# A change to a kernel

A Trainium2 kernel in Tile. Each change is traced through the code before it is run; then its result is given, and at the end why.

## The inputs

From the reference program:

~~~python
D_MODEL = 1024
BATCH = 1
SEQ = 256
DEPTH = 2
PLE_DIM = 256
HEAD_DIM = 128
MIX_WIDTH = D_MODEL
N_HEADS_A = MIX_WIDTH // (2 * HEAD_DIM)
A_QK_DIM = HEAD_DIM // 2
A_V_DIM = HEAD_DIM
N_HEADS_B = MIX_WIDTH // (2 * HEAD_DIM)
N_HEADS_C = MIX_WIDTH // HEAD_DIM
ROPE_THETA = 500000.0
ROPE_FRACTION = 4
QBLK = 128
DILATED_PATTERNS = ((128, 1), (512, 4), (2048, 16))
FORGET_BIAS_INIT = 2.0
RMS_EPS = 1e-6
N_EVEN = (DEPTH + 1) // 2
N_ODD = DEPTH // 2
A_QK_WIDTH = N_HEADS_A * 2 * A_QK_DIM
A_V_WIDTH = N_HEADS_A * A_V_DIM
B_WIDTH = N_HEADS_B * HEAD_DIM
EVEN_IN = 2 * A_QK_WIDTH + A_V_WIDTH + 3 * B_WIDTH + N_HEADS_B + MIX_WIDTH
ODD_IN = 4 * MIX_WIDTH
GRID_W = 64
CTX_LEN = 256
HEAD_DIM_2 = 64
A_HEADS = (D_MODEL // HEAD_DIM_2) // 2
A_KV_HEADS = 2
A_WIDTH = A_HEADS * HEAD_DIM_2
B_HEADS = (D_MODEL // HEAD_DIM_2) // 2
B_WIDTH_2 = B_HEADS * HEAD_DIM_2
DECAY_LORA = 64
ICLR_LORA = 64
GATE_LORA = 128
C_HEADS = D_MODEL // HEAD_DIM_2
C_KV_HEADS = 4
def setup_inputs(seed=0):
    out = dict(first_inputs(seed))
    for name, value in second_inputs(seed + 1).items():
        if name != "x":
            out[name + "_2"] = value
    return out
def setup_inputs(seed=0):
    import zlib
    import numpy as np
    out = dict(_drawn_inputs(seed))
    spreads = {}
    factors = {'norm_g': 4.308,
     'b_forget': 64.0,
     'qn_a': 8.0,
     'kn_a': 8.0,
     'qn_b': 8.0,
     'kn_b': 8.0,
     'lam_q1': 8.0,
     'lam_q2': 2.767,
     'subln_g': 8.0,
     'qn_c': 8.0,
     'kn_c': 8.0,
     'b_mod_2': 11.476,
     'q_gain_2': 64.0,
     'k_gain_2': 64.0,
     'rwkv_w2_2': 5.659,
     'rwkv_a0_2': 3.381,
     'rwkv_a2_2': 2.744,
     'rwkv_k_k_2': 64.0,
     'rwkv_k_a_2': 59.576,
     'rwkv_gn_w_2': 64.0,
     'rwkv_gn_b_2': 64.0,
     'sink_2': 177.449,
     'ctx_2': 5.187,
     'c_ctx_2': 5.608,
     'ffn_in_2': 4.73,
     'ffn_out_2': 4.756,
     'rwkv_r_k_2': 8.0,
     'odd_w_in_2': 8.0,
     'odd_w_out_2': 8.0}
    for name, (base, spread) in spreads.items():
        noise = np.random.default_rng([zlib.crc32(name.encode()), seed]).standard_normal(out[name].shape)
        drawn = base * np.exp(spread * noise) if base else spread * noise
        out[name] = __import__('jax').numpy.asarray(drawn.astype(out[name].dtype))
    for name, factor in factors.items():
        out[name] = (out[name] * factor).astype(out[name].dtype)
    return out
~~~

## The kernel

This version passes the check below. Parts that the changes do not touch are left out, as marked.

~~~python
import functools
import itertools
import math
from contextlib import ExitStack
import numpy as np
import concourse.bass as bass
import concourse.tile as tile
from concourse import mybir
from concourse._compat import with_exitstack
F32 = mybir.dt.float32
F32R = mybir.dt.float32r
AF = mybir.ActivationFunctionType
ALU = mybir.AluOpType
AX = mybir.AxisListType
PSUM = bass.MemoryType.PSUM
NEG = -1.0e30
# ... lines 17 to 23 stand in the diff
RW = 2
PRE = 1
WARM = 0
EN = 3
KT = 0
KB = 3
KS = 2
ORDER = (0, 0, 1) * 40
# ... lines 32 to 41 left out
def kernel_body(ctx: ExitStack, tc: tile.TileContext, A: dict, out: bass.AP, taps=None):
    nc = tc.nc
    V, S, E = nc.vector, nc.scalar, nc.tensor
    taps = taps or {}
    cpool = ctx.enter_context(tc.tile_pool(name="cpool", bufs=1))
    sm = ctx.enter_context(tc.tile_pool(name="sm", bufs=3))
    uid = [0]
    def nm(s):
        uid[0] += 1
        return f"{s}_{uid[0]}"
    psum, pstack = {}, []
    def open_psum(**conf):
        cm = tc.tile_pool(name=nm("pp"), bufs=1, space=PSUM)
        pool = cm.__enter__()
        pstack.append(cm)
        for tag, n in conf.items():
            psum[tag] = (pool, n)
    def close_psum():
        pstack.pop().__exit__(None, None, None)
    def pst(tag):
        pool, n = psum[tag]
        return pool.tile([128, 512], F32, tag=tag, name=nm(tag), bufs=n)
# ... lines 64 to 66 left out
    def const(name, pool=cpool, tag=None, queue=nc.sync):
        src = A[name]
        t = pool.tile(list(src.shape), F32, tag=tag or name, name=nm(name))
        queue.dma_start(out=t, in_=src)
        return t
# ... lines 72 to 78 left out
        V.tensor_tensor(out=lo, in0=src, in1=r32(hi), op=ALU.subtract)
    def wraw(src):
        raw = wpool[1].tile([128, 1024], F32, tag="wraw", name=nm("raw"), bufs=4)
        nc.sync.dma_start(out=raw[:, :src.shape[-1]], in_=src)
        return raw
    def wload(src, whole=False, raw=None):
        n = src.shape[-1]
        wp = wpool[1]
        raw = wraw(src) if raw is None else raw
        hi = wp.tile([128, 1024], F32R, tag="whi", name=nm("whi"), bufs=3)
# ... lines 89 to 92 left out
        E.matmul(out=ps, lhsT=ah, rhs=bh, start=first, stop=False)
        E.matmul(out=ps, lhsT=ah, rhs=bl, start=False, stop=False)
        E.matmul(out=ps, lhsT=al, rhs=bh, start=False, stop=last)
    def tt(o, a, b, op):
        V.tensor_tensor(out=o, in0=a, in1=b, op=op)
    def ts(o, a, s1, s2=None, op0=ALU.mult, op1=ALU.add):
        if s2 is None:
            V.tensor_scalar(out=o, in0=a, scalar1=s1, scalar2=None, op0=op0)
        else:
            V.tensor_scalar(out=o, in0=a, scalar1=s1, scalar2=s2, op0=op0, op1=op1)
    def stt(o, a, s, b, op0, op1):
        V.scalar_tensor_tensor(out=o, in0=a, scalar=s, in1=b, op0=op0, op1=op1)
# ... lines 105 to 109 left out
        V.reciprocal(out=r, in_=s)
# ... lines 111 to 117 left out
    def bc(ap, n):
        return ap.unsqueeze(2).to_broadcast([ap.shape[0], ap.shape[1], n])
# ... lines 120 to 133 left out
    def open_half(i, width=512):
# ... lines 135 to 138 left out
        for lst, tag in ((xh, "xh"), (xl, "xl")):
            t = pool.tile([128, 4, width], F32R, tag=tag, name=nm(tag))
            xb[i].append(t)
# ... lines 142 to 144 left out
    def close_half(i):
        halves.pop(i).__exit__(None, None, None)
    wpool = [None] * 5
    def open_w():
        wpool[0] = tc.tile_pool(name=nm("wp"), bufs=1, side="right")
        wpool[1] = wpool[0].__enter__()
    def close_w():
        wpool[0].__exit__(None, None, None)
    def open_wm(bufs=4):
        wpool[4] = bufs
        wpool[2] = tc.tile_pool(name=nm("wm"), bufs=1, side="right")
        wpool[3] = wpool[2].__enter__()
    def close_wm():
        wpool[2].__exit__(None, None, None)
# ... lines 159 to 162 left out
    raws = []
    for k in range(0, 8, 2):
        nc.sync.dma_start(out=xres[:, k:k + 2, 0:256], in_=A["xT"][:, k:k + 2])
        if len(raws) < RW:
            raws.append(wraw(A["w_in_even"][4, k // 2]))
# ... lines 168 to 173 stand in the diff
            E.transpose(ps[:, j * 128:(j + 1) * 128], s, ident)
        copy(dst, ps[:, :len(srcs) * 128])
    def acopy(d, s):
        S.copy(out=d, in_=s)
    def vcopy(d, s):
        V.tensor_copy(out=d, in_=s)
    def sumsq(wk, cols):
        n = cols.stop - cols.start
        acc = wk.tile([128, n], F32, tag="acc", name=nm("acc"), bufs=2)
        for k in range(8):
            if k == 0:
                S.activation(out=acc[:, :n], in_=xres[:, 0, cols], func=AF.Square)
            else:
                sq = wk.tile([128, n], F32, tag="sq", name=nm("sq"), bufs=2)
                S.activation(out=sq[:, :n], in_=xres[:, k, cols], func=AF.Square)
                tt(acc[:, :n], acc[:, :n], sq[:, :n], ALU.add)
        ps = pst("sc")
        for t in range(n // 128):
            E.matmul(out=ps[:, t:t + 1], lhsT=acc[:, t * 128:(t + 1) * 128], rhs=ones[:, 0:1], start=True, stop=True)
# ... lines 193 to 236 stand in the diff
    rate = list(FT)
    def fill(n=1):
        for _ in range(n):
            next(stream[0], None)
    def weave(*gens):
        live = [[iter(g), n] for g, n in gens]
# ... lines 243 to 248 left out
    def merge(order, *gens):
        for i in order:
            next(gens[i], None)
            yield
        for g in gens:
            yield from g
    def drain():
        for _ in stream[0]:
            pass
    def rope_tables(pool, half):
        dim = half * 2
        inv = const(f"inv{half}", pool)
        posi = pool.tile([128, 2], mybir.dt.int32, tag="posi", name=nm("posi"))
        nc.sync.dma_start(out=posi, in_=A["positions"])
        pos = pool.tile([128, 2], F32, tag="pos", name=nm("pos"))
        vcopy(pos, posi)
        res = []
        for t in range(2):
            ang = pool.tile([128, half], F32, tag=f"ang{half}", name=nm("ang"), bufs=2)
            ts(ang, inv, pos[:, t:t + 1])
            both = []
            for shift, add in ((0.25, math.pi / 2), (0.0, 0.0)):
                n = pool.tile([128, half], F32, tag=f"rn{half}", name=nm("rn"), bufs=2)
                r = pool.tile([128, half], F32, tag=f"rr{half}", name=nm("rr"), bufs=2)
                ts(n, ang, 1.0 / (2 * math.pi), shift)
                ts(n, n, 12582912.0, op0=ALU.add)
                ts(n, n, 12582912.0, op0=ALU.subtract)
# ... lines 276 to 284 left out
                o = pool.tile([128, half], F32, tag=f"sc{half}{add > 0}", name=nm("sc"), bufs=2)
# ... lines 286 to 289 left out
    def gain_tables(pool, gain, cs, half):
        d = gain.shape[-1]
        res = []
        for t in range(2):
            cos, sin = cs[t]
            C = pool.tile([128, d], F32, tag=nm("C"), name=nm("C"))
# ... lines 296 to 329 left out
    def qk_heads(wk, ps, rstd, G, rope, gain, post, dst):
# ... lines 331 to 336 left out
        ss, rs = small(G, "ss"), small(G, "rs")
        V.tensor_reduce(out=ss, in_=sq.rearrange("p (g d) -> p g d", g=G), axis=AX.X, op=ALU.add)
# ... lines 339 to 343 left out
        if rope is not None:
            C, Z = rope
# ... lines 346 to 390 left out
        V.tensor_tensor_reduce(out=s[:, :n], in0=ps, in1=bias, scale=-1.0, scalar=3.0e38, op0=ALU.add, op1=ALU.min, accum_out=m)
        S.activation(out=p[:, :n], in_=s[:, :n], func=AF.Exp, bias=m, scale=-1.0, accum_out=z)
        return p, z
    def pv(wk, p, n, vt, c, o):
        nk = n // 128
        pt = wk.tile([128, 256], F32, tag="pt", name=nm("pt"), bufs=3)
        ps = pst("tr")
# ... lines 398 to 404 left out
    def even_layer(l):
        with tc.tile_pool(name=nm("ev"), bufs=1) as pk, tc.tile_pool(name=nm("evw"), bufs=2) as wk:
# ... lines 407 to 535 left out
    def odd_layer(l):
        with tc.tile_pool(name=nm("od"), bufs=1) as pk, tc.tile_pool(name=nm("odw"), bufs=2) as wk:
# ... lines 538 to 576 left out
    def ple(l, en=None):
        with tc.tile_pool(name=nm("pl"), bufs=1) as pk, tc.tile_pool(name=nm("plw"), bufs=2) as wk:
# ... lines 579 to 608 left out
    class Entry:
        def __init__(self, l, i, T, tags=("sc", "sc", "sc", "sc"), ahead=True):
# ... lines 611 to 613 left out
            self.acc = self.tile("acc", 512)
# ... lines 615 to 621 left out
        def tile(self, tag, n, bufs=1):
            return (self.left or self.wk).tile([128, n], F32, tag=tag, name=nm(tag), bufs=bufs)
        def raw(self, k, vs):
# ... lines 625 to 650 left out
        def spread(self, copy=True, t0=0, n=None):
# ... lines 652 to 657 left out
            if copy:
                self.rb = self.tile("rbs", 512)
                acopy(self.rb[:, :self.T], ps[:, :self.T])
        def norm(self, k):
            m, i, T = mods[self.l], self.i, self.T
            x, y = self.tile("nx", 512, 2), self.tile("ny", 512, 2)
            tt(x[:, :T], xres[:, k, :T], (self.ps if k < EN else self.rb)[:, :T], ALU.mult)
            for v in range(T // 256):
                c = slice(v * 256, v * 256 + 256)
                S.activation(out=y[:, c], in_=x[:, c], func=AF.Identity, scale=m[:, i + 1, k, v:v + 1], bias=m[:, i, k, v:v + 1])
            split(xh[k][:, :T], xl[k][:, :T], y[:, :T])
        def norm_half(self, k, v):
            m, i, c = mods[self.l], self.i, slice(v * 256, v * 256 + 256)
            y, b = self.tile("ny", 256, 3), m[:, i, k, v:v + 1]
            stt(y, xres[:, k, c], m[:, i + 1, k, v:v + 1], self.ps[:, 0:256], ALU.mult, ALU.mult)
            S.activation(out=xh[k][:, c], in_=y, func=AF.Identity, bias=b)
            stt(xl[k][:, c], y, b, r32(xh[k][:, c]), ALU.add, ALU.subtract)
        def products(self, ws):
            T = self.T
            pss = [pst("mm")[:, :T] for _ in ws]
            for k in range(8):
                f = slice(k * 128, (k + 1) * 128)
                for ps, (hi, lo, raw) in zip(pss, ws):
# ... lines 681 to 683 left out
                if k == KB:
                    ps = pst(self.tags[1])
                    for n, w in enumerate(ws):
                        for g in range(8):
                            a = g % 4 * 32
                            E.matmul(out=ps[a:a + 32, n * 128:(n + 1) * 128], lhsT=self.bz[:, g], rhs=w[2][:, g * 128:(g + 1) * 128],
                                     start=g < 4, stop=g > 3)
                    row = self.tile("row", 384)
                    acopy(row[:, :128 * len(ws)], ps[:, :128 * len(ws)])
                if k == KS:
                    self.spread()
            ps = pst(self.tags[3])
            for n in range(len(ws)):
                E.matmul(out=ps[:, 2 * n:2 * n + 2], lhsT=row[:, n * 128:(n + 1) * 128], rhs=msel[:, 0:2], start=True, stop=True)
            self.add = small(6, "bs")
            vcopy(self.add[:, :2 * len(ws)], ps[:, :2 * len(ws)])
# ... lines 700 to 707 stand in the diff
    ple(0)
    tap("h2", xres[:, :, 0:256])
    odd_layer(1)
    tap("h3", xres[:, :, 0:256])
    drain()
    for k in range(8):
        nc.sync.dma_start(out=xres[:, k, 256:512], in_=A["ctxT"][:, k])
# ... lines 715 to 718 left out
    def resid(l, i, T):
        m = mods[l]
        def ev(k, ps):
            for v in range(T // 256):
                c = slice(v * 256, v * 256 + 256)
                stt(xres[:, k, c], ps[:, c], m[:, i, k, v:v + 1], xres[:, k, c], ALU.mult, ALU.add)
        return ev
    def also(ev, en, n=8):
        def both(k, ps):
# ... lines 728 to 730 left out
            elif not en.ahead:
                en.square(k, slice(0, en.T))
            elif k < n:
                en.raw(k, tuple(range(en.T // 256)))
            if en.store is not None:
                nc.sync.dma_start(out=en.store[:, k], in_=xres[:, k])
# ... lines 737 to 742 stand in the diff
                if part == 0:
                    cm = tc.tile_pool(name=nm("ffe"), bufs=1)
                    en.left = cm.__enter__()
                    ws = [wload(A["ffn_in"][l, s, u // 2, u % 2], True) for u in range(2 if T == 512 else 3)]
# ... lines 747 to 753 left out
                    for v in range(T // 256):
                        c = slice(v * 256, v * 256 + 256)
                        S.activation(out=g[:, c], in_=g[:, c], func=AF.Silu, bias=en.add[:, v:v + 1])
                        stt(g[:, c], up[:, c], en.add[:, 2 + v:3 + v], g[:, c], ALU.add, ALU.mult)
# ... lines 758 to 764 left out
                for j in range(1 - min(part, 1), nf):
                    pss = []
                    first = gate1 if part == 0 and j == 1 else None
                    for u in range(2):
                        if u == 0 and first is not None:
                            continue
                        hi, lo = wload(A["ffn_in"][l, s, f0 + j, u])
                        fill(fills[2])
                        ps = pst("mm")
                        for k in range(8):
                            w = slice(k * 128, (k + 1) * 128)
                            mm3(ps[:, :T], hi[:, w], lo[:, w], xh[k][:, :T], xl[k][:, :T], k == 0, k == 7)
                        pss.append(ps)
# ... lines 778 to 785 left out
                if part == 2 and nxt:
                    drain()
# ... lines 788 to 794 left out
    def head_norm(wk, x, G, post):
        sq = wk.tile([128, 512], F32, tag="qsq", name=nm("qsq"), bufs=1)
        S.activation(out=sq[:, :G * 64], in_=x, func=AF.Square)
        ss, rs = small(G, "ss"), small(G, "rs")
        V.tensor_reduce(out=ss, in_=sq[:, :G * 64].rearrange("p (g d) -> p g d", g=G), axis=AX.X, op=ALU.add)
# ... lines 800 to 812 left out
    def gqa(get, units, store, sink=None, mask=None, tags=("sc", "tr", "po")):
        for q, kv, nk, qS, K, vt in units:
            N = nk * 128
            if True:
                den, nmx, rz = (small(4, c) for c in ("den", "nmx", "rz"))
                pt = get("gpt")[:, :4 * N].rearrange("p (j a q) -> p j a q", j=nk, a=4)
# ... lines 819 to 873 left out
    def halves_of(wk, y, G, dup, dst):
# ... lines 875 to 885 left out
        for i in range(0, n, 4):
            transpose4(dst[:, i:i + 4], [r32(yy[:, i + j].rearrange("p a d -> p (a d)")) for j in range(4)],
                       lambda o, s: (acopy if i else vcopy)(o, s.rearrange("p (j t) -> p j t", j=4)))
    def even_mixer(l, en):
        T = 512
        close_psum()
        with tc.tile_pool(name=nm("em"), bufs=1) as pk, tc.tile_pool(name=nm("rf"), bufs=2) as fp, \
                tc.tile_pool(name=nm("emd"), bufs=1, space=bass.MemoryType.DRAM) as dp:
            open_psum(fr=1, wm=1)
            open_psum(mm=3, sc=1, tr=1, gg=1)
            def dram(name, *shape):
                return dp.tile([128, *shape], F32, tag=name, name=name)
            D = dict(q=dram("qd", 4, 8, 128), k=dram("kd", 4, 512), vv=dram("vvd", 4, 128), o=dram("oTd", 8, 512), g=dram("gd", 4, 512), x=en.store, f=dram("fd", 12, 512), lo=dram("lod", 3, 512), v=dram("vd", 4, 512))
            rc = const("rcols", pk)
            C = {n: const(n, pk) for n in ("rwkv_w2", "rwkv_a2", "rtri", "gmask", "tmask", "eye2", "sgn")}
            a0 = const("rwkv_a0", pk)
            C["ha0"] = pk.tile([128, 2, 4], F32, tag="ha0", name="ha0")
            ts(C["ha0"], a0, 0.5)
            C["kah"] = pk.tile([128, 2, 4], F32, tag="kah", name="kah")
            ts(C["kah"][:, 0], rc[:, 1], 0.5)
            ts(C["kah"][:, 1], rc[:, 1], -0.5, 1.0)
            bon = pk.tile([128, 4, 8], F32, tag="bon", name="bon")
            order = []
            for i, (t0, t1) in enumerate(((2, 3), (0, 1))):
                order += [dict(d=d, t=t, u=u, i=i) for u, (d, t) in enumerate(((0, t0), (1, t1), (0, t1), (1, t0)))]
            dq = [dp.tile([64, 1040], F32, tag=f"dq{n}", name=nm("dq")) for n in range(NS)]
            dy = [dp.tile([64, 1040], F32, tag=f"dy{n}", name=nm("dy")) for n in range(NS)]
# ... lines 913 to 919 stand in the diff
            ts(c0, c0, -1.0, 1.0)
            def shift(j, x, f):
                S.activation(out=f, in_=x, func=AF.Copy, scale=c0[:, j:j + 1])
                f2, x2 = f.rearrange("p (s t) -> p s t", s=2), x.rearrange("p (s t) -> p s t", s=2)
                stt(f2[:, :, 1:256], x2[:, :, 0:255], mu[:, 0, j:j + 1], f2[:, :, 1:256], ALU.mult, ALU.add)
                stt(f2[:, :, 0:255], x2[:, :, 1:256], mu[:, 1, j:j + 1], f2[:, :, 0:255], ALU.mult, ALU.add)
                return f
            def low(j, f):
                if j != 1:
                    S.activation(out=f, in_=f, func=AF.Tanh if j == 0 else AF.Sigmoid)
                nc.sync.dma_start(out=D["lo"][:, j], in_=f)
            with tc.tile_pool(name=nm("emn"), bufs=1) as wk:
                en.left = wk
                pss = en.products([wload(A["even_r"][12 + j], True) for j in range(2)])
                for k in range(EN):
                    en.norm(k)
                for j in range(2):
                    z, f = en.tile("fu", 512), en.tile("fg", 512, 2)
                    tt(z, pss[j], en.rb, ALU.mult)
                    for v in range(2):
                        c = slice(v * 256, v * 256 + 256)
                        ts(z[:, c], z[:, c], en.add[:, 2 * j + v:2 * j + v + 1], op0=ALU.add)
# ... lines 942 to 944 left out
                pre = {14: wload(A["even_r"][14]), 4: wload(A["even_r"][4])} if GA[0][0] == "l" else {}
                prek = [wload(A["even_kv"][g]) for g in range(2)] if GA[0][0] == "k" else ()
                preq = [wload(A["even_q"][0])] if GA[1][0] == "q" else ()
            en.close()
            close_wm()
            close_x()
            held = [tc.tile_pool(name=nm("ru"), bufs=2), tc.tile_pool(name=nm("rs"), bufs=1)]
            C["up"], C["us"] = [held[0].__enter__(), None], held[1].__enter__()
            with tc.tile_pool(name=nm("ga"), bufs=1) as ga, tc.tile_pool(name=nm("emw"), bufs=2) as wk:
                zt = ga.tile([128, 260], F32, tag="zt", name="zt")
                V.memset(zt, 0.0)
# ... lines 956 to 976 left out
                def do_k(_):
                    pss = proj_tok(A["even_kv"], 4, 256, 4, pre=prek)
                    for t in range(4):
# ... lines 980 to 983 left out
                        rs = head_norm(wk, x, 2, None)
# ... lines 985 to 993 left out
                def do_q(_):
                    pss = proj_tok(A["even_q"], 4, pre=preq)
                    for t in range(4):
# ... lines 997 to 999 left out
                        rs = head_norm(wk, x, 8, 0.125)
# ... lines 1001 to 1009 left out
                def shifted(j):
                    hi, lo = pre.pop(j, None) or wload(A["even_r"][j])
                    ps = pst("mm")
                    for k in range(8):
                        w = slice(k * 128, (k + 1) * 128)
# ... lines 1015 to 1018 left out
                def do_r(f):
# ... lines 1020 to 1024 left out
                    stt(rk, rf, rc[:, 2, f:f + 1], kf, ALU.mult, ALU.mult)
                    ps = pst("fr")
                    for i, x in enumerate((sq, rk)):
                        for t in range(4):
                            c = 8 * i + 2 * t
                            E.matmul(out=ps[:, c:c + 2], lhsT=x[:, t * 128:(t + 1) * 128], rhs=hsel, start=True, stop=True)
                    vcopy(bon[:, :, 2 * f:2 * f + 2], ps[:, 8:16].rearrange("p (t a) -> p t a", t=4))
                    rs = small(8, "kkrs")
                    rsq(rs, ps[:, 0:8], 1.0, 1e-6, tag="kk")
                    ps = pst("fr")
                    for t in range(4):
                        rb = wk.tile([128, 2, 64], F32, tag="rb", name=nm("rb"))
                        vcopy(rb, bc(rs[:, 2 * t:2 * t + 2], 64))
                        E.matmul(out=ps[:, t * 128:(t + 1) * 128], lhsT=rb.rearrange("p a b -> p (a b)"), rhs=ident, start=True, stop=True)
                    kk = wk.tile([128, 512], F32, tag="kk", name=nm("kk"), bufs=1)
                    stt(kk, kf, rc[:, 0, f:f + 1], ps, ALU.mult, ALU.mult)
                    for i, x in enumerate((rf, kf, kk)):
                        nc.sync.dma_start(out=D["f"][:, 4 * i + f], in_=x)
                units = [rwkv_in(fp, C, D, un) for un in order]
# ... lines 1044 to 1047 left out
                def solve(u):
                    rwkv_solve(C, order[u])
                def do_v(f):
                    vf = shifted(8 + f)
                    stage(D["v"][:, :, f * 128:(f + 1) * 128], 4, [vf[:, t * 128:(t + 1) * 128] for t in range(4)])
# ... lines 1053 to 1059 stand in the diff
            close_half(0)
            open_psum(gg=1, m=2, y=1, sc=1, tr=1)
            rwkv(C, D, order, (front, back, solve), bon, yac)
            for cm in reversed(held):
                cm.__exit__(None, None, None)
            return mixed(l, D, yac)
    def rwkv(C, D, order, stages, bon, yac):
        front, back, solve = stages
        with tc.tile_pool(name=nm("rk"), bufs=1) as pk:
            eye2 = C["eye2"]
            C["lw"] = []
            for n in range(2):
                C["lw"].append([pk.tile([128, 4, 4, 64], F32, tag=f"lw{n}{ch}", name=nm("lw")) for ch in range(2)])
# ... lines 1073 to 1075 left out
            for n in range(2):
                x = pk.tile([128, 2, 2, 4, 64], F32, tag=f"si{n}", name=nm("si"))
                nc.gpsimd.memset(x, 0.0)
                for par in range(2):
                    hb = half(1 - par)
# ... lines 1081 to 1090 stand in the diff
                def steps(p):
                    tiles = ((2, 3), (0, 1))[p // 2]
                    z = {(un["d"], un["t"]): un["z"] for un in order[4 * (p // 2):2 * p + 2]}
                    for n in (0, 1) if p % 2 == 0 else (2, 3):
                        yield from rwkv_step(n, tiles, z, si, yac)
                ahead = 2
                for n in range(8 + ahead):
# ... lines 1098 to 1103 left out
                    if n >= ahead:
                        u = n - ahead
                        for _ in rwkv_maps(C, D, order[u]):
                            fill(rate[3])
                            next(side, None)
                        if u % 2:
                            for _ in steps(u // 2):
                                fill(rate[4])
                            if u == 3:
                                side = itertools.chain(*(g for t in (2, 3) for g in (gates(D, bon, tm, t), readout(D, tm, t, yac[:, t % 2], True))),
# ... lines 1114 to 1121 stand in the diff
        open_psum(**MAIN)
        open_half(0)
        open_half(1)
        open_w()
        open_x()
        open_wm()
        with tc.tile_pool(name=nm("ro"), bufs=2) as wk:
            def operand(j, c):
                o = wk.tile([128, 512], F32, tag="orel", name=nm("orel"))
                nc.sync.dma_start(out=o[:, c], in_=D["o"][:, j, c])
                split(xh[j][:, c], xl[j][:, c], o[:, c])
            side = []
            for t in (0, 1):
                tm = {n: wk.tile([128, 512], F32, tag="ro" + n, name=nm("ro")) for n in ("G", "H", "y2")}
                for i, n in enumerate("GH"):
                    nc.sync.dma_start(out=tm[n], in_=D["g"][:, 2 * t + i])
                side.append(readout(D, tm, t, yac[:, t], False))
            for j in range(4):
                operand(j, slice(0, 512))
            side = itertools.chain(*side)
            def ahead(m):
                nc.sync.dma_start(out=xres[:, m], in_=D["x"][:, m])
                next(side, None)
                if m >= 4:
                    operand(m, slice(256, 512))
            out_proj(A["even_out"], 4, xh, xl, resid(l, 5, 512), ahead)
            for _ in side:
                pass
            for t in (0, 1):
                def cp(_, s, t=t):
                    for j in range(4):
                        k, tk = 4 + j, slice(t * 128, (t + 1) * 128)
# ... lines 1154 to 1156 left out
            out_proj(A["even_out"], 4, xh[4:], xl[4:], also(resid(l, 5, 512), en, 4), k0=4)
            for k in range(4, 8):
                en.raw(k, (0, 1))
# ... lines 1160 to 1165 left out
    def gates(D, bon, tm, t):
        G, H = tm["G"], tm["H"]
# ... lines 1168 to 1174 left out
        ps = pst("fr")
        E.matmul(out=ps, lhsT=tm["gl"][:, tok], rhs=tm["g2"], start=True, stop=True)
# ... lines 1177 to 1182 left out
    def readout(D, tm, t, y, turn):
        y2 = tm["y2"]
        yg, y2g = (a.rearrange("p (h d) -> p h d", h=8) for a in (y, y2))
        s1, s2, mean, rs = (small(8, c) for c in ("gm", "gv", "gu", "gr"))
        V.tensor_reduce(out=s1, in_=yg, axis=AX.X, op=ALU.add)
# ... lines 1188 to 1191 left out
        V.tensor_reduce(out=s2, in_=y2g, axis=AX.X, op=ALU.add)
# ... lines 1193 to 1202 left out
    def even_attention(D, pool, tags):
        def get(tag):
            n, b = (512, 2) if tag == "gp" else (2048, 1)
            return pool.tile([128, n], F32, tag=tag, name=nm(tag), bufs=b)
        def store(q, kv, s):
            o = pool.tile([128, 2, 128], F32, tag="go", name=nm("go"), bufs=2)
            acopy(o, s)
            nc.sync.dma_start(out=D["o"][:, 2 * kv:2 * kv + 2, q * 128:(q + 1) * 128], in_=o)
        def units():
            vv = pool.tile([128, 4, 128], F32, tag="vv", name="vv1")
            nc.sync.dma_start(out=vv, in_=D["vv"])
            u = []
            for kv in range(2):
                for q, nk in enumerate((4, 4, 2, 2)):
                    if q == 0:
                        yield from u
                        u = []
                        K = pool.tile([128, 2, 512], F32R, tag="K", name=nm("K"))
                        nc.sync.dma_start(out=r32(K), in_=D["k"][:, 2 * kv:2 * kv + 2])
                    qS = pool.tile([128, 4, 128], F32R, tag="qS", name=nm("qS"), bufs=2)
                    nc.sync.dma_start(out=r32(qS), in_=D["q"][:, q, 4 * kv:4 * kv + 4])
                    u.append((q, kv, nk, qS, K[:, :, 512 - nk * 128:], vv[:, 4 - nk:, kv * 64:(kv + 1) * 64]))
                    if len(u) > 1:
                        yield u.pop(0)
            yield from u
        return gqa(get, units(), store, tags=tags)
# ... lines 1229 to 1238 left out
            return pool.tile(list(shape), F32, tag=tag, name=nm(tag), **({"bufs": bufs} if bufs else {}))
        wa = w512("wa", (128, 2, 128))
        nc.sync.dma_start(out=wa[db], in_=D["lo"][db, 0:2, tok])
        ps = pst("fr")
        E.matmul(out=ps, lhsT=wa[db, 0], rhs=C["rwkv_w2"][db, :], start=True, stop=True)
# ... lines 1244 to 1252 left out
        ps = pst("fr")
# ... lines 1254 to 1260 left out
        ps = pst("fr")
# ... lines 1262 to 1264 left out
        at, kd = ak[:, :, 0:4:3], ak[:, :, 1:3]
# ... lines 1266 to 1314 left out
        yield dict(ar=ar, g=g)
# ... lines 1316 to 1373 left out
        ps = pst("m")
# ... lines 1375 to 1377 left out
        ps = pst("m")
# ... lines 1379 to 1415 left out
        ps = pst("y")
# ... lines 1417 to 1423 left out
        ps = pst("y")
# ... lines 1425 to 1436 left out
    def odd_mixer(l, en):
        with tc.tile_pool(name=nm("om"), bufs=1) as pk, tc.tile_pool(name=nm("omw"), bufs=2) as wk:
# ... lines 1439 to 1466 left out
            pss = proj_tok(A["odd_kv"], 3, tok0=1)
            for t in range(3):
                x = wk.tile([128, 256], F32, tag="ks", name=nm("ks"))
                y = wk.tile([128, 256], F32, tag="ky", name=nm("ky"))
                acopy(vt[:, t], pss[t][:, 256:512])
                acopy(x, pss[t][:, 0:256])
# ... lines 1473 to 1482 left out
            def attend(c):
                units = [(q, kv, 3, qS[:, 4 * kv:4 * kv + 4, q * 128:(q + 1) * 128], K[:, kv], vt[:, :, kv * 64:(kv + 1) * 64])
                         for kv in (2 * c, 2 * c + 1) for q in range(2)]
                return gqa(get, units, store, (sk0, sink, pads), wmask, ("mm", "sc", "po"))
            oc = [[t[:, :, 256:512] for t in xb[c]] for c in range(2)]
            def proj(c):
                ev = resid(l, 5, 256)
                return out_steps(A["odd_out"], 4, [oc[c][0][:, k] for k in range(4)], [oc[c][1][:, k] for k in range(4)], also(ev, en) if c else ev, k0=4 * c)
            ob = oc[0]
            weave((queries(1), 1), (attend(0), 18), (stream[0], 8))
            ob = oc[1]
            weave((attend(1), 4), (proj(0), 1))
            for _ in stream[0]:
                pass
            en = Entry(l, 6, 256)
# ... lines 1498 to 1504 stand in the diff
    en = ffn(0, 0, 512, en, (0, 3, 512, ("sc", "gg", "tr", "sc")), xd)
# ... lines 1506 to 1521 stand in the diff
    en = ffn(1, 1, 256, en, (None, 0, 256))
    tap("f6", xres)
    with tc.tile_pool(name="fin", bufs=1) as wk:
        en.left = wk
# ... lines 1526 to 1533 left out
    close_wm()
# ... lines 1535 to 1538 left out
def _cols(v):
    n = v.shape[-1] // 128
    return np.moveaxis(v.reshape(v.shape[:-1] + (n, 128)), -1, 0)
def _rows(*vs):
    r = np.concatenate([np.asarray(v).reshape(-1) for v in vs])
    return np.broadcast_to(r, (128, r.size))
def _kmaj(w):
    return w.reshape(w.shape[0] // 128, 128, w.shape[1]).transpose(1, 0, 2)
def _feat_chunks(w):
    k = w.shape[0] // 128
    m = w.shape[1] // 128
    return w.reshape(k, 128, m, 128).transpose(2, 1, 0, 3).reshape(m, 128, k * 128)
def _tok_chunks(w, width=512, kper=2):
    n = w.shape[1] // width
    return w.reshape(8 // kper, kper, 128, n, width).transpose(3, 0, 2, 1, 4).reshape(n, 8 // kper, 128, kper * width)
def _constants():
    i = np.arange(128)
    t = np.arange(256)
    f = np.float32
    c = {"ident": np.eye(128, dtype=f)}
    q = np.arange(256).reshape(2, 128)
    causal = q[:, :, None] >= t[None, None, :]
    c["cmask"] = np.where(causal, 0.0, NEG).astype(f).transpose(1, 0, 2)
    d = q[:, :, None] - t[None, None, :]
    cnt = ((d >= 0) & (d <= 128)).astype(int) + ((d >= 0) & (d % 4 == 0)) + ((d >= 0) & (d % 16 == 0))
    c["dmask"] = np.where(cnt > 0, np.log(np.maximum(cnt, 1)), NEG).astype(f).transpose(1, 0, 2)
    win = np.where((np.abs(d) <= 128) & (t >= 128), 0.0, NEG)[:, :, 128:]
    c["wmask"] = np.concatenate([win, np.zeros((2, 128, 256))], -1).astype(f).transpose(1, 0, 2)
    c["pads"] = (i[:, None] + 1).astype(f)
    c["tri"] = (q[:, :, None] <= t[None, None, :]).astype(f).transpose(1, 0, 2)
    same = (i[:, None] // 64) == (i[None, :] // 64)
    a, b = i[:, None], i[None, :]
    sc = -0.5 * math.exp(-0.5)
    c["rtri"] = np.stack([same & (a <= b), same & (a >= b)], 1).astype(f) * f(sc)
    r, s = np.arange(64)[:, None], np.arange(64)[None, :]
    gm = np.stack([np.stack([s > r, s >= r], 1), np.stack([s < r, s <= r], 1)], 1).astype(f)
    gm = np.concatenate([gm, gm], 0)[:, :, ::-1].reshape(128, 2, 1, 128)
    own = np.where((i[:, None] // 64) == np.arange(2)[None, :], -1.0, 1.0).astype(f)
    c["sgn"] = own
    c["gmask"] = gm * own[:, None, :, None]
    low = [((r // n > s // n) & (r // (2 * n) == s // (2 * n))).astype(f) for n in (16, 32)]
    tm = np.stack([np.stack([m, m.T], 1) for m in low], 1)
# ... lines 1581 to 1586 stand in the diff
    ang = np.concatenate([(t // 64).astype(f)[:, None] * inv, (t % 64).astype(f)[:, None] * inv], -1).astype(np.float64)
    cos, sin = np.repeat(np.cos(ang), 2, -1), np.repeat(np.sin(ang), 2, -1)
    sin[:, 0::2] *= -1
    c["ropec"] = np.stack([cos, sin], 1).astype(f).reshape(2, 128, 2, 64).transpose(1, 0, 2, 3)
    for h, v in INV_FREQ.items():
        c[f"inv{h}"] = np.broadcast_to(np.array(v, f), (128, h))
    return c
def _layout(x):
    o = dict(_constants())
    o["xT"] = x["x"][0].T.reshape(8, 128, 256).transpose(1, 0, 2)
    o["ctxT"] = x["ctx_2"][0].T.reshape(8, 128, 256).transpose(1, 0, 2)
    o["pT"] = x["p"][:, 0].transpose(0, 2, 1).reshape(2, 2, 128, 256).transpose(0, 2, 1, 3)
    o["positions"] = x["positions"][0].reshape(2, 128).T
    o["norm_g"] = _cols(x["norm_g"])
    w = x["w_in_even"][0]
    o["w_in_even"] = np.concatenate([_tok_chunks(w[:, a:a + 512]) for a in (0, 512, 1536, 2048, 1024, 2560, 3076, 3588)], 0)
    o["w_f"] = _kmaj(w[:, 3072:3076]).reshape(128, 32)
    o["b_forget"] = _rows(x["b_forget"])
    o["rows_a"] = _rows(x["qn_a"], x["kn_a"], x["qn_b"], x["kn_b"], x["subln_g"])
    lam = np.stack([x["lam_q1"][0], x["lam_k1"][0], x["lam_q2"][0], x["lam_k2"][0]]).reshape(1, 2, 2, 64)
    o["lam"] = np.broadcast_to(lam, (128, 2, 2, 64))
    o["w_out_even"] = _feat_chunks(x["w_out_even"][0])
    o["w_in_odd"] = _tok_chunks(x["w_in_odd"][0])
    o["rows_c"] = _rows(x["qn_c"], x["kn_c"])
    o["w_out_odd"] = _feat_chunks(x["w_out_odd"][0])
    o["w_ple"] = np.stack([_feat_chunks(v).reshape(2, 4, 128, 256).transpose(0, 2, 1, 3).reshape(2, 128, 1024) for v in x["w_ple"]])
# ... lines 1613 to 1619 stand in the diff
    fo = x["ffn_out_2"]
    parts = [[[_feat_chunks(w[f0 * 128:(f0 + n) * 128]) for f0, n in FF_PARTS] for w in v] for v in fo]
    o["ffn_out8"] = np.stack([np.stack([w[0] for w in v]) for v in parts])
    o["ffn_out7"] = np.stack([np.stack([np.stack(w[1:]) for w in v]) for v in parts])
    w = x["even_w_in_2"][0]
    o["even_q"] = _tok_chunks(w[:, 0:512])[0]
    o["even_kv"] = _tok_chunks(w[:, 512:768], 256, 4)[0]
# ... lines 1627 to 1631 left out
    o["rwkv_w2"] = x["rwkv_w2_2"][0].reshape(128, 512)
    o["rwkv_a0"] = _cols(x["rwkv_a0_2"][0])
    o["rwkv_a2"] = x["rwkv_a2_2"][0].reshape(128, 512)
    o["rwkv_g2"] = x["rwkv_g2_2"][0]
    o["rcols"] = _cols(np.stack([x["rwkv_k_k_2"][0], x["rwkv_k_a_2"][0], x["rwkv_r_k_2"][0].reshape(512)]))
    o["gn"] = np.broadcast_to(np.stack([x["rwkv_gn_w_2"][0], x["rwkv_gn_b_2"][0]]), (128, 2, 512))
    w = x["odd_w_in_2"][0]
    o["odd_q"] = _tok_chunks(w[:, 0:1024])
    o["odd_kv"] = _tok_chunks(w[:, 1024:1536])[0]
# ... lines 1641 to 1644 left out
def _build(arrays, taps=()):
    import concourse.bacc as bacc
    nc = bacc.Bacc("TRN2", target_bir_lowering=False, num_devices=1)
    A = {n: nc.dram_tensor(f"in_{n}", a.shape, mybir.dt.from_np(a.dtype), kind="ExternalInput").ap() for n, a in arrays.items()}
    out = nc.dram_tensor("out_0", (128, 8, 256), F32, kind="ExternalOutput").ap()
    tp = {n: (nc.dram_tensor(f"tap_{n}", s, F32, kind="ExternalOutput").ap() if s else None) for n, s in dict(taps).items()}
    with tile.TileContext(nc) as tc:
        kernel_body(tc, A, out, tp)
# ... lines 1653 to 1660 left out
~~~

## The check

Each version is built for the chip and then run in the instruction-level simulator with its race detector on. The run must end, and the outputs must be finite and agree with the reference within bounds. A version can fail by a data race, a semaphore race, a deadlock, NaN or inf, wrong values, a read of memory that it has not written, or a refusal by the build. The simulator fills memory that was never written with NaN and refuses most reads of bytes that still belong to an earlier tile. Tile gives a tile its slot at its first write; tiles of one tag take their slots in the order in which the code first writes them, while other ready work may be reordered; a deadlock over slots is found when the kernel is built.

## Change 1, to the kernel above

~~~diff
--- before.py
+++ after.py
@@ -17,7 +17,7 @@
 NS = 4
 GA = "l0 q0 r0 r1 r2 r3 k0 f0 v0 b0 s0 f1 f2 b1 f3 s1 v1 v2 v3"
 GA = [(c[0], int(c[1])) for c in GA.split()]
-NM = 72
+MA = 2
 FT = (2, 1, 2, 0, 2)
 FE = {8: (2, 2, 2, 1, 2), 9: (2, 2, 2, 0, 2)}
 FR = 1
@@ -168,6 +168,11 @@
     open_wm()
     open_psum(**MAIN)
     msel = const("msel", queue=nc.scalar)
+    dsel = const("dsel", queue=nc.scalar)
+    mod_c = cpool.tile([128, 8, 2], F32, tag="modc", name="modc")
+    mod_1 = cpool.tile([128, 34], F32, tag="mod1", name="mod1")
+    V.memset(mod_1, 0.0)
+    V.memset(mod_1[:, 2:3], 1.0)
     def transpose4(dst, srcs, copy, tag="tr"):
         ps = pst(tag)
         for j, s in enumerate(srcs):
@@ -193,44 +198,100 @@
         r = small(n // 128, "rstd")
         rsq(r, ps[:, :n // 128], 1.0 / 1024, 1e-6, tag="nm")
         return r
-    mods = {}
+    mods, mpool = {}, [None]
     md = ctx.enter_context(tc.tile_pool(name="md", bufs=1))
-    def modulation(l):
+    def vectors(l):
         m = cpool.tile([128, 9, 8, 2], F32, tag=f"mod{l}", name=nm("mod"))
         mods[l] = m
+        bm = md.tile([128, 72], F32, tag="bm", name=nm("bm"))
+        nc.sync.dma_start(out=bm, in_=A["b_mod"][l])
+        return m, bm
+    def modulation_first():
+        m, bm = vectors(0)
         cc = md.tile([128, 8, 2], F32, tag="cc", name=nm("cc"))
         nc.sync.dma_start(out=cc, in_=A["cvec"])
         cz = md.tile([128, 8, 42], F32, tag="cz", name=nm("cz"))
         V.memset(cz, 0.0)
         S.activation(out=cz[:, :, 10:12], in_=cc, func=AF.Silu)
-        bm = md.tile([128, 72], F32, tag="bm", name=nm("bm"))
-        nc.sync.dma_start(out=bm, in_=A["b_mod"][l])
-        for r in range(3):
-            ps = pst("wm")
-            for hf in range(2):
-                for c in range(6):
-                    for g in range(2):
-                        raw = wpool[3].tile([128, 4, 256], F32, tag="mraw", name=nm("raw"), bufs=wpool[4])
-                        nc.sync.dma_start(out=raw.rearrange("p a b -> p (a b)"), in_=A["w_mod"][l, 12 * r + 6 * hf + c, g])
-                        for j in range(4):
-                            E.matmul(out=ps[32 * j:32 * j + 32, hf * 256:hf * 256 + 256], lhsT=cz[:, 4 * g + j, 10 - 2 * c:42 - 2 * c], rhs=raw[:, j],
-                                     start=c == 0 and g == 0, stop=c == 5 and g == 1)
-                        if hf * c * g < 5:
-                            yield
-            row = wpool[3].tile([128, 512], F32, tag="row", name=nm("row"), bufs=1)
-            acopy(row, ps)
-            pt = pst("wm")
-            for j in range(4):
-                E.matmul(out=pt[:, 12 * j:12 * j + 12], lhsT=row[:, j * 128:(j + 1) * 128], rhs=msel, start=True, stop=True)
-            for hf in range(2):
-                mv = m[:, 3 * r:3 * r + 3].rearrange("p i k v -> p (i k) v")[:, 12 * hf:12 * hf + 12].rearrange("p (c u) v -> p u c v", u=2)
-                bv = bm[:, 24 * r + 12 * hf:24 * r + 12 * hf + 12].rearrange("p (c u) -> p u c", u=2)
-                pv_ = pt[:, 24 * hf:24 * hf + 24].rearrange("p (u c v) -> p u c v", u=2, v=2)
-                for u in range(2):
-                    tt(mv[:, u], pv_[:, u], bc(bv[:, u], 2), ALU.add)
-            ts(m[:, 3 * r + 1], m[:, 3 * r + 1], 1.0, op0=ALU.add)
-            if r != 1:
-                ts(m[:, 3 * r + 2], m[:, 3 * r + 2], 0.5)
+        vcopy(mod_c, cz[:, :, 10:12])
+        mods["bm"] = bm
+        ps = pst("wm")
+        for hf in range(2):
+            for c in range(6):
+                for g in range(2):
+                    raw = wpool[3].tile([128, 4, 256], F32, tag="mraw", name=nm("raw"), bufs=wpool[4])
+                    nc.sync.dma_start(out=raw.rearrange("p a b -> p (a b)"), in_=A["w_mod0"][6 * hf + c, g])
+                    for j in range(4):
+                        E.matmul(out=ps[32 * j:32 * j + 32, hf * 256:hf * 256 + 256], lhsT=cz[:, 4 * g + j, 10 - 2 * c:42 - 2 * c], rhs=raw[:, j],
+                                 start=c == 0 and g == 0, stop=c == 5 and g == 1)
+                    if hf * c * g < 5:
+                        yield
+        row = wpool[3].tile([128, 512], F32, tag="row", name=nm("row"), bufs=1)
+        acopy(row, ps)
+        pt = pst("wm")
+        for j in range(4):
+            E.matmul(out=pt[:, 12 * j:12 * j + 12], lhsT=row[:, j * 128:(j + 1) * 128], rhs=msel, start=True, stop=True)
+        for hf in range(2):
+            mv = m[:, 0:3].rearrange("p i k v -> p (i k) v")[:, 12 * hf:12 * hf + 12].rearrange("p (c u) v -> p u c v", u=2)
+            bv = bm[:, 12 * hf:12 * hf + 12].rearrange("p (c u) -> p u c", u=2)
+            pv_ = pt[:, 24 * hf:24 * hf + 24].rearrange("p (u c v) -> p u c v", u=2, v=2)
+            for u in range(2):
+                tt(mv[:, u], pv_[:, u], bc(bv[:, u], 2), ALU.add)
+        ts(m[:, 1], m[:, 1], 1.0, op0=ALU.add)
+        ts(m[:, 2], m[:, 2], 0.5)
+        yield
+    def modulation(l, rs):
+        if l in mods:
+            m, bm = mods[l], mods["bm"]
+        else:
+            m, bm = vectors(l)
+        work = [(r, q, k) for r in rs for q in range(3) for k in range(8)]
+        raws = []
+        def load(n):
+            if n < len(work):
+                r, q, k = work[n]
+                raw = wpool[3].tile([128, 1024], F32, tag="mraw", name=nm("raw"), bufs=wpool[4])
+                nc.sync.dma_start(out=raw, in_=A["w_mod"][l, 3 * r + q, k])
+                raws.append(raw)
+        for n in range(MA):
+            load(n)
+        for n, (r, q, k) in enumerate(work):
+            load(n + MA)
+            nv = 1 if l == 1 and r == 2 else 2
+            if k == 0:
+                acc = mpool[0].tile([128, 2, 1024], F32, tag="macc", name=nm("macc"))
+                if q == 0:
+                    ps = pst("wm")
+            raw = raws.pop(0)
+            for v in range(nv):
+                c = mod_c[:, k, v:v + 1]
+                if k == 0:
+                    ts(acc[:, v], raw, c)
+                else:
+                    stt(acc[:, v], raw, c, acc[:, v], ALU.mult, ALU.add)
+            if k == 7:
+                for v in range(nv):
+                    for hf in range(2):
+                        j = 2 * v + hf
+                        E.matmul(out=ps[32 * j:32 * j + 32], lhsT=mod_1[:, 2 - q:34 - q], rhs=acc[:, v, hf * 512:hf * 512 + 512],
+                                 start=q == 0, stop=q == 2)
+                if q == 2:
+                    yield
+                    row = wpool[3].tile([128, 512], F32, tag="row", name=nm("row"), bufs=1)
+                    p = slice(0, 64 * nv)
+                    acopy(row[p], ps[p])
+                    pt = pst("wm")
+                    for j in range(4):
+                        E.matmul(out=pt[:, 12 * j:12 * j + 12], lhsT=row[p, j * 128:(j + 1) * 128], rhs=dsel[p], start=True, stop=True)
+                    pq = pt[:, 0:48].rearrange("p (k j q) -> p j q k", k=4, j=4)
+                    bv = bm[:, 24 * r:24 * r + 24].rearrange("p (q k) -> p q k", q=3)
+                    for v in range(nv):
+                        for hf in range(2):
+                            h = slice(4 * hf, 4 * hf + 4)
+                            tt(m[:, 3 * r:3 * r + 3, h, v], pq[:, 2 * v + hf], bv[:, :, h], ALU.add)
+                    ts(m[:, 3 * r + 1, :, 0:nv], m[:, 3 * r + 1, :, 0:nv], 1.0, op0=ALU.add)
+                    if r != 1:
+                        ts(m[:, 3 * r + 2, :, 0:nv], m[:, 3 * r + 2, :, 0:nv], 0.5)
             yield
     stream = [iter(())]
     fills = [0, 0, 0]
@@ -700,8 +761,7 @@
             return pss
         def close(self):
             self.cm.__exit__(None, None, None)
-    both = [modulation(n) for n in range(2)]
-    stream[0] = itertools.islice(both[0], 24)
+    stream[0] = modulation_first()
     fills[:] = [1, 0, 0]
     even_layer(0)
     tap("h1", xres[:, :, 0:256])
@@ -737,6 +797,7 @@
         return both
     def ffn(l, s, T, en, nxt, store=None):
         with tc.tile_pool(name=nm("ff"), bufs=1) as pk, tc.tile_pool(name=nm("ffw"), bufs=2) as wk:
+            mpool[0] = pk
             hh = pk.tile([128, 8, 512], F32R, tag="hh", name=nm("hh"))
             hl = pk.tile([128, 8, 512], F32R, tag="hl", name=nm("hl"))
             for part, (f0, nf) in enumerate(FF_PARTS):
@@ -913,7 +974,6 @@
             for n, un in enumerate(order):
                 un["dq"], un["dy"], un["u"], un["up"] = dq[n % NS], dy[n % NS], n % 2, n % 4 // 2
             yac = pk.tile([128, 2, 512], F32, tag="yac", name="yac")
-            rest, stream[0] = stream[0], iter(())
             mu = const("rwkv_mu", pk)
             c0 = pk.tile([128, 15], F32, tag="c0", name="c0mu")
             tt(c0, mu[:, 0], mu[:, 1], ALU.add)
@@ -1053,7 +1113,6 @@
                 do = dict(k=do_k, q=do_q, l=do_l, r=do_r, v=do_v, f=front, b=back, s=solve)
                 for what, n in GA:
                     do[what](n)
-            stream[0] = rest
             close_psum()
             close_w()
             close_half(1)
@@ -1081,10 +1140,8 @@
                     for d in range(2):
                         acopy(x[hb, d, par], eye2[hb].unsqueeze(1).to_broadcast([64, 4, 64]))
                 si.append(x)
-            open_wm(2)
             with tc.tile_pool(name=nm("ru"), bufs=2) as up, tc.tile_pool(name=nm("rw"), bufs=1) as wk, tc.tile_pool(name=nm("at"), bufs=1) as ap:
-                mod, att = stream[0], even_attention(D, ap, ("sc", "tr", "tr"))
-                stream[0] = merge(ORDER, mod, att)
+                stream[0] = merge(ORDER, iter(()), even_attention(D, ap, ("sc", "tr", "tr")))
                 C["up"][1], C["wk"] = up, wk
                 tm = gate_consts(D, pk)
                 side = iter(())
@@ -1114,8 +1171,7 @@
                                                        *(gates(D, bon, tm, t) for t in (0, 1)))
                 for _ in side:
                     fill(FR)
-                fill(NM + 60)
-            close_wm()
+                drain()
     def mixed(l, D, yac):
         close_psum()
         close_psum()
@@ -1498,7 +1554,7 @@
             for _ in proj(1):
                 pass
         return en
-    stream[0] = itertools.islice(both[0], 24)
+    stream[0] = modulation(0, (1, 2))
     fills[:] = [0, 1, 1]
     dpool = ctx.enter_context(tc.tile_pool(name="xd", bufs=1, space=bass.MemoryType.DRAM))
     xd = dpool.tile([128, 8, 512], F32, tag="xrd", name="xrd")
@@ -1506,16 +1562,17 @@
     drain()
     tap("m0", mods[0])
     tap("f1", xres)
-    stream[0] = itertools.chain(both[0], itertools.islice(both[1], 48))
     en = even_mixer(0, en)
     tap("f2", xres)
     if "stop2" in taps:
         return
+    late = modulation(1, (0, 1, 2))
+    stream[0] = itertools.islice(late, 41)
     en = ffn(0, 1, 512, en, (1, 0, 512))
     tap("f3", xres)
+    stream[0] = late
     en = ffn(1, 0, 512, en, (1, 3, 512, ("sc",) * 4, False))
     tap("f4", xres)
-    stream[0] = both[1]
     fills[:] = [0, 0, 0]
     en = odd_mixer(1, en)
     tap("f5", xres)
@@ -1581,6 +1638,7 @@
     c["tmask"] = np.concatenate([tm, tm], 0)
     c["eye2"] = np.concatenate([np.eye(64, dtype=f)] * 2, 0)
     c["msel"] = (i[:, None] % 32 == np.arange(12)).astype(f)
+    c["dsel"] = (i[:, None] == np.arange(12) // 3 * 32 + np.arange(12) % 3).astype(f)
     c["hsel"] = np.stack([i < 64, i >= 64], 1).astype(f)
     nf = 16
     inv = (10000.0 ** (-np.arange(nf) / nf)).astype(f)
@@ -1613,7 +1671,8 @@
     o["w_ple_gate"] = np.stack([_feat_chunks(v) for v in x["w_ple_gate"]])
     cv = np.stack([x["c_2"][0], x["c_ctx_2"]])
     o["cvec"] = _cols(cv).transpose(0, 2, 1)
-    o["w_mod"] = np.stack([_tok_chunks(v, 256, 4) for v in x["w_mod_2"]])
+    o["w_mod0"] = _tok_chunks(x["w_mod_2"][0][:, :3072], 256, 4)
+    o["w_mod"] = np.stack([v.reshape(8, 128, 9, 1024).transpose(2, 0, 1, 3) for v in x["w_mod_2"]])
     o["b_mod"] = np.stack([v.reshape(72, 128).T for v in x["b_mod_2"]])
     fi = x["ffn_in_2"]
     o["ffn_in"] = np.stack([np.stack([_feat_chunks(w).reshape(2, 22, 128, 1024).transpose(1, 0, 2, 3) for w in v]) for v in fi])
~~~

### Trace

1. The hunks in order.
- `NM` is removed, `MA = 2` is added.
- New cpool tiles: `dsel` [128,12], `mod_c` [128,8,2], `mod_1` [128,34] (zeros, column 2 set to one).
- `modulation` is split into `vectors`, `modulation_first` (layer 0, r=0; tags `mraw`, `row`, PSUM `wm`) and a new `modulation(l, rs)` (tags `mraw`, `macc` in `mpool[0]`, `row`, `wm`).
- The first stream becomes `modulation_first()`.
- `ffn` sets `mpool[0] = pk`.
- `even_mixer` loses the parking and restoring of the stream.
- `rwkv` loses `open_wm(2)`/`close_wm()`; `fill(NM + 60)` becomes `drain()`.
- Streams at top level: `modulation(0, (1, 2))`, `islice(late, 41)`, then `late`.
- Host: `dsel`, `w_mod0`, `w_mod` as [2,9,8,128,1024].

2. `modulation_first` is the old r=0 trip. `_tok_chunks(w[:, :3072], 256, 4)` has shape [12,2,128,1024] and the index `6*hf + c` runs to 11. It yields 23 times plus once, which matches the old `islice(both[0], 24)`. `vcopy(mod_c, ...)` follows the Silu and precedes every reader of `mod_c`.

3. Arithmetic of `modulation`. `w_mod[l, 3r+q, k][p, n]` is row k*128+p, column (3r+q)*1024+n. `mod_c[p,k,v]` is silu(c_v[k*128+p]), so `acc[p,v,n]` is the partial sum over k on partition p. `mod_1[:, 2-q:34-q]` has its ones in local column q, so output row 32j+q receives the partition sum for j = 2v+hf.

4. Is the PSUM group sound? The Trainium skill, PSUM — Partial Sum Buffer, states that a first matmul clears the written bits over the bank only in the quadrants it writes. Each j owns one quadrant, with `start=q == 0`. At q=0 all 32 rows by 512 columns are written, and q=1,2 add zeros outside their own row. `acopy(row[p], ps[p])` therefore reads written data, for nv=1 partitions 0:64 from j=0,1.

5. The turn. `dsel` column 3j+q selects partition 32j+q. `pt[n', 12*jj + 3j + q]` matches `"p (k j q)"` with k=4, j=4, q=3. Feature hf*512 + jj*128 + n' is chunk 4*hf+jj, which is slice `h`. `bm` column 24r + 8q + k matches `bv`. For nv=1 only j=0,1 are read. `m[:, 6:9, :, 1]` of layer 1 stays unwritten, and its printed readers run at T=256, v=0 only.

6. `mraw` slots. With MA=2 at most three raws are live, and `open_wm()` defaults to `bufs=4`. Every printed remaining `open_wm` call takes the default, so no slot cycle forms here.

7. Yield count. `work` has 24 items per r, each ending in `yield`, plus one more `yield` at q=2, k=7. That makes 25 steps per r. Step s runs item n=s-1 for s up to 24, and step 25 finishes r=0. Steps 26 to 41 run items 24 to 39, which are r=1, q=0 and q=1, k=0..7. `islice(late, 41)` thus stops after r=1, q=1, k=7 and its matmuls.

8. Does `acc` cross a pool boundary? `ffn` holds `if part == 2 and nxt: drain()`, so the 41 steps end inside `ffn(0, 1)`. The last `acc` of that pool is consumed by the q=1 matmuls at step 41. Item 40 has k=0 and takes a new `acc` from the next `pk`, since `mpool[0] = pk` opens `ffn`. This holds as long as no `fill` runs between the two calls, and the top level shows none.

9. What else crosses? Raws for items 40 and 41 are already loaded in `wpool[3]`, and the `wm` tile `ps` of r=1 has an open group. Both need their pools to stay open across the two calls. `mixed` opens `MAIN` and `open_wm()`, and no close is printed between the calls. Whether `ffn` closes them lies in lines left out. `wm` is allocated only inside the modulation generators, and `pt` comes after `acopy(row, ps)`, so a single slot suffices.

10. Readers against writers in trace order. A Tile read traced before its write depends on nothing. `ffn(0,0)` uses m[0:3] of layer 0, and its `nxt` (0,3) needs r=1, covered by the drain at part 2. `ffn(0,1)` reads m[6:9] of layer 0, written before that same drain ends. Its `nxt` (1,0) needs r=0 of layer 1, complete at step 25 of 41. `ffn(1,0)` has `late` fully drained by part 2, before `nxt` (1,3). `ffn(1,1)` finds r=2 done, and the stream is empty for `odd_mixer`.

11. Stream state in `even_mixer`. `drain()` follows `ffn(0,0)`, so the stream is exhausted and the removed parking lines change nothing. In `rwkv`, `merge(ORDER, iter(()), att)` ends with `yield from g`, so `drain()` finishes the attention before `mixed` reads `D["o"]`. The removed `open_wm(2)`/`close_wm()` pair is balanced. After `rwkv` the stream is exhausted for the fills in `mixed`.

12. Tag `bm`. `md` has one slot. The layer 0 tile is last read at r=2 in `ffn(0,0)`, and the layer 1 tile is written at the first step of `late`, later. `l in mods` holds for 0 and not for 1, so `mods["bm"]` is used only for layer 0. `mods[1]` exists once `late` first steps, which is no later than the part 2 drain.

13. Operands and neighbours. `stt(acc, raw, c, acc)` has all SBUF inputs starting at partition 0. The final `tt` has one PSUM input. The matmul outputs start at 32j, with 512 fp32 columns in one bank, and `row[p]` and `dsel[p]` both start at 0. The matmuls use column tiles, not row tiles, so the shared bank is allowed (the Trainium skill, PSUM — Partial Sum Buffer).

14. Space. `macc` adds 2*1024*4 = 8192 bytes per partition to `pk` of each `ffn`, beside `hh` and `hl` at 16 KiB each. cpool grows by 48+64+136 bytes before padding. `rwkv` frees the `wm` pool. The remaining `ffn` tiles and `xres` are left out, so the total cannot be formed. During part 0 the pool `ffe` is open above `pk`, and Tile sizes a pool from its tags, so only the total matters.

15. Weighing. No printed line gives a certain fault. The possible ones, by order met: SBUF overflow from `macc` at build, then a pool closing between the two `ffn` calls, both resting on unseen lines. The riskiest new access is the resumption of `late` in `ffn(1,0)`. It is closed by the cut at 41, which ends on a finished `acc`, together with `if k == 0: acc = mpool[0].tile(...)`. The forecast is a pass.

Verdict before the run: it passes the check (chance of passing: 66 in 100).

### Result

The version deadlocked.

~~~text
DeadlockException: Deadlock detected!
Tile mod_2635_12812 (needed by I-13738, InstTensorTensor from kernel.py::97) is waiting for a slot of tag 'mod1' of pool 'cpool' (bufs=1); all of that tag's slots are held by mod1_103.
Tile macc_2824_14083 (needed by I-14084, InstTensorScalarPtr from kernel.py::100) is waiting for a slot of tag 'macc' of pool 'ff_2585' (bufs=1); all of that tag's slots are held by macc_2778_13777.
Tile raw_2835_14157 (needed by I-14158, InstDMACopy from kernel.py::254) is waiting for a slot of tag 'mraw' of pool 'wm_2477' (bufs=4); all of that tag's slots are held by raw_2812_14002, raw_2818_14042, raw_2823_14081, raw_2830_14122.
Tile wm_2779_13778 (needed by I-14046, InstMatmult from kernel.py::276) is waiting for a slot of tag 'wm' of pool 'pp_2467' (bufs=1); all of that tag's slots are held by wm_2772_13733.
Tile whi_3034_15462 (needed by I-15464, InstTensorCopy from kernel.py::78) is waiting for a slot of tag 'whi' of pool 'wp_2474' (bufs=3); all of that tag's slots are held by whi_2986_15240, whi_2989_15246, whi_3028_15426.
Tile raw_3044_15535 (needed by I-15536, InstDMACopy from kernel.py::82) is waiting for a slot of tag 'wraw' of pool 'wp_2474' (bufs=4); all of that tag's slots are held by raw_2985_15238, raw_2988_15244, raw_3033_15460, raw_3039_15500.
Tile nx_3013_15370 (needed by I-15372, InstTensorTensor from kernel.py::97) is waiting for a slot of tag 'nx' of pool 'ffe_2984' (bufs=2); all of that tag's slots are held by nx_3009_15356, nx_3011_15363.
If the tiles on a line above must be live at the same time, raise bufs= for their tag or give some of them another tag.
  line 1716, in kernel: nc = _build(arrays)
  line 1710, in _build: with tile.TileContext(nc) as tc:
~~~

## Trying a fix

The first line of the message is the root: `mod_2635_12812` waits for tag 'mod1' of 'cpool', one slot, held by `mod1_103`. The holder is the change's constant `mod_1`, made with `tag="mod1"`. The waiter is made in `vectors(1)`, where `tag=f"mod{l}"` also gives "mod1". Its first write, I-13738, is the `tt` of r=0. Later matmuls of `late` still read `mod_1`, so its slot is not free, and they come behind that `tt`: I-14046 needs `wm_2779_13778`, whose slot `wm_2772_13733` likely is the `pt` it reads. The `macc`, `mraw`, `nx`, `whi` and `wraw` lines likely follow from this stall. Both tiles must live together, so a repair needs a separate tag or a raised `bufs=` for this one. Renaming the constant leaves `mod0` and `mod1` to the vectors; the printed `modc` and `dsel` do not clash.

~~~diff
--- before.py
+++ after.py
@@ -171,5 +171,5 @@
     dsel = const("dsel", queue=nc.scalar)
     mod_c = cpool.tile([128, 8, 2], F32, tag="modc", name="modc")
-    mod_1 = cpool.tile([128, 34], F32, tag="mod1", name="mod1")
+    mod_1 = cpool.tile([128, 34], F32, tag="modpick", name="modpick")
     V.memset(mod_1, 0.0)
     V.memset(mod_1[:, 2:3], 1.0)
~~~

With its own tag the constant no longer holds the slot that the layer 1 vectors need, so I-13738 can write, `pt` is released and the `wm`, `macc` and `mraw` queues move on. The cost is one more cpool slot of 34 fp32 values, 136 bytes per partition before padding. The risks left are the SBUF total, which rests on unseen lines, and a second fault behind the deadlock, such as the cut at 41. A pass is the likelier end. Chance of passing: 82 in 100.

The patched version read memory that it had not written, or went out of bounds.

~~~text
RuntimeError: Attempt to read data for sbuf tensor mod_2635_12812 (id: 1964) accessed memory that's partially uninitialized
~~~

### A second try, on top of the first

The deadlock is gone and a second fault that it hid now shows. `mod_2635_12812` is the layer 1 vector tile, and the message calls the bytes read partially uninitialized. For `l == 1 and r == 2` the change sets `nv = 1`, so the `tt` and `ts` lines write only v=0 of `m[:, 6:9]`. The old `modulation` wrote both. The printed v loops at T=256 stop at v=0, but `products` always makes two columns per weight, `msel[:, 0:2]`, from `self.bz`. The left-out lines that fill `bz` likely copy both v of the bias vector for `Entry(l, 6, 256)`. A repair can give v=1 finite values before that read. A zero fill beside the r=2 writes does this and keeps the saved work; zeroing all of `m` could hide a read that comes too early.

~~~diff
--- before.py
+++ after.py
@@ -286,4 +286,6 @@
                     pq = pt[:, 0:48].rearrange("p (k j q) -> p j q k", k=4, j=4)
                     bv = bm[:, 24 * r:24 * r + 24].rearrange("p (q k) -> p q k", q=3)
+                    if nv == 1:
+                        V.memset(m[:, 3 * r:3 * r + 3, :, 1], 0.0)
                     for v in range(nv):
                         for hf in range(2):
~~~

The fill writes the 24 columns left out, in the same step as the r=2 writes and before the drain in `ffn(1, 0)` ends, so every later reader of `m[:, 6:9]` finds written bytes. The zeros reach only v=1 columns, which the printed loops at T=256 do not use. No tile is added. The risk is that the unwritten read lies elsewhere, or that a later fault waits behind it. The odds favour a pass. Chance of passing: 85 in 100.

The patched version passed the check.

The run confirms both patches together; the patched version was not run on a chip. The run of the first try had already shown the deadlock gone with the new tag alone. Passing with the zero fill confirms that the v=1 columns of r=2 were read unwritten, but not which line read them: that `bz` is the reader is a guess at left-out lines. The two patches cure both faults at the cost of one small memset and a separate slot.

## Why change 1 failed

Tiles of one tag in one pool share its `bufs` slots, and a tile keeps its slot from its first write to its last access. With `bufs=1` on `cpool`, two tiles that must live together cannot share a tag unless `bufs=` is raised for that tag. Before the change no other printed tile of that pool used the tag that `f"mod{l}"` gives for l=1.

The second rule is that for most reads every element read must have been written, also one whose value is not wanted. The earlier `modulation` wrote both vectors for every r. If `bz` carries the spare column, that column is not harmless in `products`: the matmul with `msel[:, 0:2]` sums over all partitions of `row`, and a NaN times a zero is still NaN.

On a chip. The build stops while the instructions are being ordered, so no program exists and nothing reaches a chip.

The trace in hindsight. No step compared the new cpool tags with the existing ones. Step 1 listed the new tile `mod_1` without its tag, and step 12 checked only "Tag `bm`". The diff prints both tag expressions, so putting l=1 into the formatted one was enough to see the clash.

Step 14's "cpool grows by 48+64+136 bytes" is off for the failing version, since `mod_1` shared a slot there; in the patched version it has its own. The same step's "of each `ffn`" for `macc` is false too: `late` is drained in `ffn(1, 0)`, so `ffn(1, 1)` makes no `macc`. Step 15's "No printed line gives a certain fault" is false.

Step 5 noted that `m[:, 6:9, :, 1]` of layer 1 stays unwritten and cleared it on the printed readers alone. The run of the first try shows that some line does read unwritten bytes of that tile. Step 10's "finds r=2 done" passed over the same columns: only v=0 of it was written. The yield counts of steps 2 and 7 (24, 25 per r, the cut at 41) recount correctly.

To carry over. When a change adds a tile, compare its tag with every other tag of that pool, with formatted tags such as `f"mod{l}"` expanded over their values. On a match, count the tiles of that tag live together against `bufs`. When a change stops writing part of a tile, look for every reader of that part, and leave the question open while lines that may read it are left out.
